# A change to a kernel

A Trainium2 kernel in Tile. Each change is traced through the code before it is run; then its result is given, and at the end why.

## The inputs

From the reference program:

~~~python
D_MODEL = 1024
BATCH = 1
SEQ = 2048
DEPTH = 1
DEC_BATCH = 1
DEC_SEQ = 2048
PAST_LEN = 128
HEAD_DIM = 64
N_HEADS = 8
N_KV_HEADS = 2
Q_PER_KV = N_HEADS // N_KV_HEADS
ATTN_WIDTH = N_HEADS * HEAD_DIM
KV_WIDTH = N_KV_HEADS * HEAD_DIM
N_FGROUPS = 8
FGROUP_DIM = 64
F_WIDTH = N_FGROUPS * FGROUP_DIM
MIX_WIDTH = ATTN_WIDTH + F_WIDTH
IN_WIDTH = ATTN_WIDTH + 2 * KV_WIDTH + ATTN_WIDTH + F_WIDTH + F_WIDTH
PLE_DIM = 256
GRID_W = 64
Q_BLOCK = 128
ROPE_THETA = 10000.0
EPS = 1e-6
kernel_name = "hybrid_gqa_fnet_encoder"
_drawn_inputs = setup_inputs
def setup_inputs(seed: int = 0) -> dict:
    key = jax.random.key(seed)
    ks = jax.random.split(key, 16)
    f32 = jnp.float32
    nrm = lambda k, shape, s: jax.random.normal(k, shape, f32) * s
    return {
        "x_prompt": nrm(ks[0], (BATCH, SEQ, D_MODEL), 1.0),
        "x_sample": nrm(ks[1], (DEC_BATCH, DEC_SEQ, D_MODEL), 1.0),
        "p_prompt": nrm(ks[2], (DEPTH, BATCH, SEQ, PLE_DIM), 1.0),
        "p_sample": nrm(ks[3], (DEPTH, DEC_BATCH, DEC_SEQ, PLE_DIM), 1.0),
        "g_norm": 1.0 + nrm(ks[4], (DEPTH, D_MODEL), 0.02),
        "w_in": nrm(ks[5], (DEPTH, D_MODEL, IN_WIDTH), D_MODEL ** -0.5),
        "g_q": 1.0 + nrm(ks[6], (DEPTH, HEAD_DIM), 0.02),
        "g_k": 1.0 + nrm(ks[7], (DEPTH, HEAD_DIM), 0.02),
        "w_fmix": nrm(ks[8], (DEPTH, N_FGROUPS, FGROUP_DIM, FGROUP_DIM), FGROUP_DIM ** -0.5),
        "w_out": nrm(ks[9], (DEPTH, MIX_WIDTH, D_MODEL), MIX_WIDTH ** -0.5),
        "g_ple": 1.0 + nrm(ks[10], (DEPTH, D_MODEL), 0.02),
        "w_ple_gate": nrm(ks[11], (DEPTH, D_MODEL, D_MODEL), D_MODEL ** -0.5),
        "w_ple": nrm(ks[12], (DEPTH, PLE_DIM, D_MODEL), PLE_DIM ** -0.5),
        "g_final": 1.0 + nrm(ks[13], (D_MODEL,), 0.02),
    }
def setup_inputs(seed=0):
    import zlib
    import numpy as np
    out = dict(_drawn_inputs(seed))
    spreads = {}
    factors = {'g_norm': 7.738,
     'g_q': 8.0,
     'g_k': 8.0,
     'g_ple': 64.0,
     'g_final': 7.503,
     'p_prompt': 2.987,
     'p_sample': 2.979,
     'w_ple_gate': 4.461,
     'w_ple': 2.982}
    for name, (base, spread) in spreads.items():
        noise = np.random.default_rng([zlib.crc32(name.encode()), seed]).standard_normal(out[name].shape)
        drawn = base * np.exp(spread * noise) if base else spread * noise
        out[name] = __import__('jax').numpy.asarray(drawn.astype(out[name].dtype))
    for name, factor in factors.items():
        out[name] = (out[name] * factor).astype(out[name].dtype)
    return out
~~~

## The kernel

This version passes the check below. Parts that the changes do not touch are left out, as marked.

~~~python
import math
from contextlib import ExitStack
import numpy as np
import concourse.bass as bass
import concourse.tile as tile
import concourse.bass_isa as bass_isa
from concourse import mybir
F32 = mybir.dt.float32
F16 = mybir.dt.float16
I32 = mybir.dt.int32
AF = mybir.ActivationFunctionType
ALU = mybir.AluOpType
AX = mybir.AxisListType
PSUM = bass.MemoryType.PSUM
SEQ = 2048
DM = 1024
NT = 16
# ... lines 18 to 20 left out
W_EXP = 14
# ... lines 22 to 36 left out
WHOLE = 2 * NT - 2
# ... lines 38 to 47 left out
def base_order():
    p = np.arange(64)
    order = np.zeros((NT, 128), int)
# ... lines 51 to 60 left out
def token_order():
    return base_order().reshape(2, NT // 2, 128).transpose(1, 0, 2).reshape(NT, 128)
def shape_constants():
    f = np.float32
    inv = (f(10000.0) ** (-np.arange(16, dtype=f) / f(16))).astype(f)
    row = np.repeat(np.arange(32, dtype=f), 64)
# ... lines 67 to 73 left out
    for t in range(1, 8):
        groups.append([t + 16 * i for i in range(4)] + [16 - t + 16 * i for i in range(4)])
# ... lines 76 to 89 left out
    def spectrum(g, tok):
# ... lines 91 to 93 left out
        mm = 128 - m if conj else m
        i, slot = (0, 1) if mm == 64 else (groups[g].index(mm), 0)
        sg = -1.0 if conj else 1.0
        for t in range(1, 8):
            a = 2 * np.pi * ((t * tok) % SEQ) / SEQ
            ev[2 * i + slot, t], od[2 * i + slot, t] = np.cos(a), np.sin(a)
            if mm not in (0, 64):
                ev[2 * i + 1, t], od[2 * i + 1, t] = sg * np.sin(a), -sg * np.cos(a)
        alt = (-1.0) ** ((tok + sg * -mm) // 128)
        if mm != 64:
            ev[i, 0], ev[8 + i, 0] = 1.0, alt
            if mm:
# ... lines 106 to 144 left out
class Build:
    def __init__(self, ctx, tc, a, y):
# ... lines 147 to 151 left out
        self.st = ep(tc.tile_pool(name="st", bufs=2))
        self.psF = ep(tc.tile_pool(name="psF", bufs=1, space=PSUM))
        self.psG = ep(tc.tile_pool(name="psG", bufs=2, space=PSUM))
        self.grouped, self.last_stores = False, nc.sync
# ... lines 156 to 162 left out
        self.qTd = [d(f"qTd{s}", (NT, 128, 8, 128), F16) for s in range(2)]
        self.kTd = [d(f"kTd{s}", (2, 128, NT // 2, 3, 128), F16) for s in range(2)]
        self.vd = [d(f"vd{s}", (2, 128, NT, 64), F32) for s in range(2)]
        self.gd = [d(f"gd{s}", (128, NT // 2, 512), F32) for s in range(2)]
        self.gxd = [d(f"gxd{s}", (64, EVEN), F32) for s in range(2)]
        self.gfd = [d(f"gfd{s}", (NT, 128, 512), F32) for s in range(2)]
        self.fod = [d(f"fod{s}", (NT, 128, 512), F32) for s in range(2)]
# ... lines 170 to 172 left out
    def bank(self):
        self.nx += 1
        if self.grouped:
            p, n = (self.psF, "ps_f") if self.psX is None else (self.psG, "ps_g")
        elif self.psX is not None and self.nx % 8 < 5:
            p, n = self.psX, "ps_x"
        else:
            p, n = (self.psF, "ps_f") if self.nx % (8 if self.psX is not None else 3) % 5 == 2 else (self.psG, "ps_g")
        return p.tile([128, 512], F32, name=n)
    def group_bank(self):
        p, n = (self.psX, "ps_x") if self.psX is not None else (self.psG, "ps_g")
        return p.tile([128, 512], F32, name=n)
    def defer(self, fn, first=False):
        if self.dq is None:
# ... lines 187 to 192 left out
        (self.d1 if first else self.dq).append(go)
        return tk
    def defer_slow(self, fn):
        if self.dq is None:
# ... lines 197 to 202 left out
        self.slow.append(go)
# ... lines 204 to 217 left out
    def after(self, ticket, more=0):
        while self.dq is not None and (ticket[0] is None or self.nflush <= ticket[0] + more):
# ... lines 220 to 222 left out
    def rsqrt(self, x, n, u="", e=None, st=None):
        st = st or self.st
        e = e or self.nc.vector
        tl = lambda m: st.tile([128, n], F32, name=f"rs{u}{n}_{m}", tag=f"rs{u}{n}_{m}", bufs=2)
        y, hx = tl("y"), tl("hx")
        e.tensor_scalar(out=y[:].bitcast(I32), in0=x.bitcast(I32), scalar1=-0.5, scalar2=float(0x5F3759DF),
                        op0=ALU.mult, op1=ALU.add)
        e.tensor_scalar(out=hx[:], in0=x, scalar1=-0.5, scalar2=None, op0=ALU.mult)
        for it in range(3):
            t, z = tl("t"), tl(f"z{it}")
# ... lines 233 to 235 left out
            w = z if it < 2 else tl("w")
            if e is self.nc.vector:
                e.scalar_tensor_tensor(out=w[:], in0=t[:], scalar=c, in1=y[:], op0=ALU.add, op1=ALU.mult)
            else:
                e.tensor_scalar(out=t[:], in0=t[:], scalar1=c, scalar2=None, op0=ALU.add)
                e.tensor_tensor(out=w[:], in0=t[:], in1=y[:], op=ALU.mult)
            if it == 2:
                e.tensor_tensor(out=z[:], in0=y[:], in1=w[:], op=ALU.add)
            y = z
        return y
    def pow2(self, name, m, exp):
        nc, st = self.nc, self.st
        mm = st.tile([128, 1], F32, name="p2_mm")
        nc.gpsimd.partition_all_reduce(mm[:], m, 128, bass_isa.ReduceOp.max)
        return self.pow2_all(name, mm, exp)
    def pow2_all(self, name, mm, exp):
        nc, st = self.nc, self.st
        p = st.tile([128, 1], F32, name="p2_p")
        nc.vector.tensor_scalar(out=p[:], in0=mm[:], scalar1=1e-30, scalar2=None, op0=ALU.max)
        nc.vector.tensor_scalar(out=p[:].bitcast(I32), in0=p[:].bitcast(I32), scalar1=0x7F800000,
                                scalar2=None, op0=ALU.bitwise_and)
        s = self.keep(name + "_s", [128, 1])
        i = self.keep(name + "_i", [128, 1])
        nc.vector.tensor_scalar(out=s[:].bitcast(I32), in0=p[:].bitcast(I32), scalar1=-1,
                                scalar2=(254 + exp) << 23, op0=ALU.mult, op1=ALU.add)
        nc.vector.tensor_scalar(out=i[:], in0=p[:], scalar1=2.0 ** -exp, scalar2=None, op0=ALU.mult)
        return s, i
    def scaled(self, name, ap, f):
        t = self.keep(name, [128, 1])
        self.nc.vector.tensor_scalar(out=t[:], in0=ap, scalar1=f, scalar2=None, op0=ALU.mult)
# ... lines 266 to 272 stand in the diff
        e = w[:, :EVEN].rearrange("p (h c) -> p h c", c=33)[:, :, 1:32]
        o = w[:, EVEN:].rearrange("p (h c) -> p h c", c=31)
        g.tensor_tensor(out=e, in0=e, in1=o, op=ALU.add)
        g.scalar_tensor_tensor(out=o, in0=o, scalar=-2.0, in1=e, op0=ALU.mult, op1=ALU.add)
    def weights(self, blocks, stage, ahead):
        nc, st = self.nc, self.st
        sl = {}
        def load(i):
            if i < 8 * len(blocks):
                _, src, cols, _, _ = blocks[i // 8]
                sl[i] = stage(i % 8, cols)
                nc.sync.dma_start(sl[i], src[i % 8 * 128:(i % 8 + 1) * 128, :])
        for i in range(ahead):
            load(i)
            yield "loaded" if i == 7 else 0.0
        for b, (name, src, cols, g, dest) in enumerate(blocks):
            mx = st.tile([128, 8], F32, name="w_mx")
            for k in range(8):
                if name == "f":
                    self.fold_cols(sl[8 * b + k])
                nc.vector.tensor_reduce(out=mx[:, k:k + 1], in_=sl[8 * b + k], op=ALU.max, axis=AX.X,
                                        apply_absolute_value=True)
                yield 0.0
            if g is not None:
                m2 = st.tile([128, 8], F32, name="w_m2")
                nc.vector.tensor_tensor(out=m2[:], in0=mx[:], in1=g[:], op=ALU.mult)
                mx = m2
            m1 = st.tile([128, 1], F32, name="w_m1")
            nc.vector.tensor_reduce(out=m1[:], in_=mx[:], op=ALU.max, axis=AX.X, apply_absolute_value=True)
            mm = st.tile([128, 1], F32, name="p2_mm")
            nc.gpsimd.partition_all_reduce(mm[:], m1[:], 128, bass_isa.ReduceOp.max)
            if name == "ga":
                nc.gpsimd.tensor_tensor(out=m1[:], in0=m1[:], in1=mm[:], op=ALU.add)
            yield 0.0
            s, i = self.pow2_all("w_" + name, mm, W_EXP)
            self.sc[name] = i
            if g is not None:
                gs = st.tile([128, 8], F32, name="w_gs")
# ... lines 311 to 313 left out
            for k in range(8):
                w = sl.pop(8 * b + k)
                f = gs[:, k:k + 1] if g is not None else s[:]
                nc.scalar.activation(dest[:, 0, k, :], w, AF.Copy, scale=f)
                nc.vector.scalar_tensor_tensor(out=dest[:, 1, k, :], in0=w, scalar=f, in1=dest[:, 0, k, :],
                                               op0=ALU.mult, op1=ALU.subtract)
                del w
                load(8 * b + k + ahead)
                yield "split" if k == 7 else 0.0
    def weights_far(self, specs, pool):
        nc, st = self.nc, self.st
# ... lines 325 to 337 left out
        for j, (w, k) in enumerate(slices):
            load(j + AH)
            nc.vector.tensor_reduce(out=mx[:, w, k:k + 1], in_=sl.pop(j)[:], op=ALU.max, axis=AX.X,
                                    apply_absolute_value=True)
            yield
        for w, (_, _, g) in enumerate(specs):
            if g is not None:
                nc.vector.tensor_tensor(out=mx[:, w], in0=mx[:, w], in1=g[:], op=ALU.mult)
        m, mm, p = [st.tile([128, n], F32, name=f"wf_{x}", bufs=1) for x in ("m", "mm", "p")]
        nc.vector.tensor_reduce(out=m[:], in_=mx[:], op=ALU.max, axis=AX.X, apply_absolute_value=True)
        nc.gpsimd.partition_all_reduce(mm[:], m[:], 128, bass_isa.ReduceOp.max)
# ... lines 349 to 351 left out
        nc.vector.tensor_scalar(out=p[:], in0=mm[:], scalar1=1e-30, scalar2=None, op0=ALU.max)
        nc.vector.tensor_scalar(out=p[:].bitcast(I32), in0=p[:].bitcast(I32), scalar1=0x7F800000,
                                scalar2=None, op0=ALU.bitwise_and)
        nc.vector.tensor_scalar(out=s[:].bitcast(I32), in0=p[:].bitcast(I32), scalar1=-1,
                                scalar2=(254 + W_EXP) << 23, op0=ALU.mult, op1=ALU.add)
        nc.vector.tensor_scalar(out=i[:], in0=p[:], scalar1=2.0 ** -W_EXP, scalar2=None, op0=ALU.mult)
        f = {}
        for w, (name, src, g) in enumerate(specs):
# ... lines 360 to 364 left out
            if g is not None:
# ... lines 366 to 369 left out
        yield
        for j, (w, k) in enumerate(slices):
            load(j + len(slices) + AH)
            x = sl.pop(j + len(slices))
            o = pool.tile([128, 2, 512], F16, name="w_o", tag="w2k", bufs=self.nw2k)
            nc.scalar.activation(o[:, 0, :], x[:], AF.Copy, scale=f[w, k])
            nc.vector.scalar_tensor_tensor(out=o[:, 1, :], in0=x[:], scalar=f[w, k], in1=o[:, 0, :],
                                           op0=ALU.mult, op1=ALU.subtract)
            nc.sync.dma_start(self.wd[specs[w][0]][:, :, k, :], o[:])
            yield
    def embed_rows(self, pool):
        nc, st = self.nc, self.st
        src = [self.a[n].rearrange("a o (t r) d -> r (a o t) d", t=NT) for n in ("p_prompt", "p_sample")]
        self.ptd = nc.dram_tensor("ptd", (2 * NT, 128, 4, 128), F16, kind="Internal").ap()
        self.pb = self.keep("pb", [128, 2 * NT])
        tl = {}
        def load(i):
            if i < NT:
# ... lines 388 to 415 stand in the diff
            nc.sync.dma_start(self.ptd[2 * i:2 * i + 2].rearrange("t p k r -> p t k r"), pT[:])
            del x, hl, pT
    def transpose_hl(self, hl, out):
        self.nc.sync.dma_start_transpose(out.rearrange("p b k r -> p (b k) r"), hl[:].rearrange("p b c -> p (b c)"))
    def mm(self, ps, lhs, rhs, n=512, ks=8):
        i = 0
        for k in range(ks):
            for ia, ib in SPLIT3:
                self.nc.tensor.matmul(ps, lhs(ia, k), rhs(ib, k), start=(i == 0), stop=(i == 3 * ks - 1))
                i += 1
            if k + 1 < ks:
                yield 3 * n / 2400
        yield 3 * n / 2400
    def load_dft1x(self, pool, dma):
        self.dft1x = pool.tile([128, 5, 64], F32, name="dft1x", bufs=1)
        dma(self.dft1x[:], self.a["c_dft1"][1:6, :, :64].rearrange("v p c -> p v c"))
    def setup(self, tmp):
        nc, a = self.nc, self.a
# ... lines 434 to 448 left out
    def setup2(self, tmp):
        nc, a, st = self.nc, self.a, self.st
        self.gqk = []
        for n in ("g_q", "g_k"):
            gb = self.gb[n]
            m = st.tile([128, 1], F32, name="g_m")
            nc.vector.tensor_reduce(out=m[:], in_=gb[:], op=ALU.max, axis=AX.X, apply_absolute_value=True)
# ... lines 456 to 464 left out
            self.gqk.append(t)
    def channel_map(self, pool):
        nc, a = self.nc, self.a
        tl = lambda n, *s: pool.tile(list(s), F32, name=n, tag="w2k", bufs=self.nw2k)
        m12, wf = tl("m12", 64, 4, 128), tl("wfm", 64, 8, 64)
        bd = [tl("bd", 128, 512) for _ in range(2)]
# ... lines 471 to 485 left out
    def scales(self):
        st = self.st
# ... lines 488 to 509 left out
    def scales3(self):
        for n in ("pg0", "pg1"):
            self.sc["h_" + n] = self.scaled("h_" + n, self.sc[n][:], 0.5 / U_SC)
        for n in ("wp0", "wp1"):
            h = self.scaled("h_" + n, self.sc[n][:], 0.5 * 2.0 ** -W_EXP)
            self.sc["p_" + n] = self.keep("p_" + n, [128, 2 * NT])
            self.nc.vector.tensor_scalar(out=self.sc["p_" + n][:], in0=self.pb[:], scalar1=h[:], scalar2=None,
                                         op0=ALU.mult)
    def xrow(self, s, t):
        v = self.a["x_prompt" if s == 0 else "x_sample"]
        return v.rearrange("o (t r) d -> t (o r) d", t=NT)[t]
    def project(self, P, PU, W, early, later, wkv, wq, wf, wgf, wga, bg, mid):
        nc, st = self.nc, self.st
        CH, NC = 2, NT // 2
# ... lines 524 to 527 left out
        X, SU, R, HL, U, Z, QN, T1, QS, VL, RT, PQ, PK, KD, KS = ({} for _ in range(15))
        stores, stores_next = [], []
        ok = lambda j: j is not None and 0 <= j < n
# ... lines 531 to 539 left out
        def load_x(i, tt):
# ... lines 541 to 543 left out
                X.setdefault(i, []).append(x)
        def sq_u(i):
            SU[i] = st.tile([128, CH], F32, name="n_su", bufs=3)
            for tt in range(CH):
                j = P.tile([128, 2 * DM], F16, name="jk", tag="sq", bufs=1)
                nc.scalar.activation(j[:, :DM], X[i][tt][:], AF.Square, accum_out=SU[i][:, tt:tt + 1])
# ... lines 550 to 553 left out
        def newton(iq, iu, sq):
            ms = P.tile([128, 11 * CH], F32, name="n_ms", bufs=2)
            q, u = ms[:, :10 * CH].rearrange("p (t h) -> p t h", t=CH), ms[:, 10 * CH:]
            if sq is not None:
                ss = P.tile([128, CH, 10], F32, name="q_ss", bufs=2)
                nc.vector.tensor_reduce(out=ss[:], in_=sq[:], op=ALU.add, axis=AX.X)
                for m, sl, _, _ in heads:
                    nc.vector.tensor_scalar(out=q[:, :, sl], in0=ss[:, :, sl], scalar1=self.sc["ms_" + m][:],
                                            scalar2=EPS, op0=ALU.mult, op1=ALU.add)
            else:
                nc.vector.memset(ms[:, :10 * CH], 1.0)
            if iu is not None:
                nc.vector.tensor_scalar(out=u, in0=SU.pop(iu)[:], scalar1=1.0 / DM / U_SC ** 2,
                                        scalar2=EPS / U_SC ** 2, op0=ALU.mult, op1=ALU.add)
            else:
                nc.vector.memset(u, 1.0)
            r = self.rsqrt(ms[:], 11 * CH, "q", st=P)
            if iu is not None:
                R[iu] = r[:, 10 * CH:]
            if sq is not None:
# ... lines 574 to 579 left out
        def hi_u(i):
            HL[i] = []
            for tt in range(CH):
                hl = PU.tile([128, 2, DM], F16, name="hl", bufs=2)
                nc.scalar.activation(hl[:, 0, :], X[i][tt][:], AF.Copy, scale=R[i][:, tt:tt + 1])
                HL[i].append(hl)
        def lo_u(i, tt):
# ... lines 587 to 591 left out
            nc.vector.scalar_tensor_tensor(out=hl[:, 1, :], in0=X[i][tt][:], scalar=R[i][:, tt:tt + 1],
                                           in1=hl[:, 0, :], op0=ALU.mult, op1=ALU.subtract)
            self.transpose_hl(hl, uc[:, tt])
            if tt == 1:
                del X[i], HL[i], R[i]
        def mm_q(i, tt):
            PQ[i, tt] = self.bank()
            uc = U[i]
            self.drain(self.mm(PQ[i, tt][:], lambda b, k: uc[:, tt, b, k, :], lambda b, k: W["q"][:, b, k, :]))
        def mm_kv(i, tt):
            PK[i, tt] = self.bank()
            uc = U[i]
            self.drain(self.mm(PK[i, tt][:, :256], lambda b, k: uc[:, tt, b, k, :], lambda b, k: W["kv"][:, b, k, :],
                               256))
        def mm_tile(i, tt):
            s, c = steps[i]
            t = c * CH + tt
            if tt == 0:
                Z[i] = (P.tile([128, CH, 10, 64], F32, name="z", bufs=2),
                        P.tile([128, CH, 2, 64], F32, name="vs", bufs=2))
            z, vs = Z[i]
            if (i, tt) not in PQ:
                mm_q(i, tt)
                mm_kv(i, tt)
            pq, pkv = PQ.pop((i, tt)), PK.pop((i, tt))
            nc.scalar.activation(z[:, tt, 0:8, :], v3(pq[:]), AF.Copy)
            nc.scalar.activation(z[:, tt, 8:10, :], v3(pkv[:, 0:128]), AF.Copy)
            nc.scalar.activation(vs[:, tt], v3(pkv[:, 128:256]), AF.Copy, scale=V_SC)
# ... lines 620 to 627 stand in the diff
            QN[i] = qn = P.tile([128, CH, 10, 64], F32, name="qn", bufs=1)
            nc.gpsimd.tensor_tensor(out=qn[:], in0=Z[i][0][:], in1=rs[:].unsqueeze(3).to_broadcast([128, CH, 10, 64]),
                                    op=ALU.mult)
            T1[i] = t1 = P.tile([128, CH, 10, 64], F32, name="t1", bufs=2)
            rt = RT[i]
            for _, sl, nh, g in heads:
                nc.gpsimd.tensor_tensor(out=t1[:, :, sl, :], in0=qn[:, :, sl, :],
                                        in1=rt[:, g, :, 0:64].unsqueeze(2).to_broadcast([128, CH, nh, 64]),
                                        op=ALU.mult)
            del Z[i]
        def rope_q(i):
            qn, t1, rt = QN.pop(i), T1[i], RT.pop(i)
            t2 = P.tile([128, CH, 10, 64], F32, name="t2", bufs=1)
            r5 = lambda ap: ap.rearrange("p h (a b c) -> p h a b c", a=2, b=2)
            for _, sl, nh, g in heads:
                for tt in range(CH):
                    gv = rt[:, g, tt, 64:128].rearrange("p (a b c) -> p a b c", a=2, b=2)
                    for b in range(2):
# ... lines 646 to 649 left out
            nc.gpsimd.tensor_tensor(out=t1[:], in0=t1[:], in1=t2[:], op=ALU.add)
# ... lines 651 to 664 left out
        def lo_q(i):
# ... lines 666 to 676 left out
            for tt in range(CH):
# ... lines 678 to 680 left out
                stores_next.append(lambda t=t, qT=qT: self.last_stores.dma_start(self.qTd[s][t], qT[:]))
# ... lines 682 to 684 left out
            stores_next.append(lambda: self.last_stores.dma_start(self.kTd[s][:, :, c].rearrange("v p y r -> p v y r"), kT[:]))
        def sweep_part(us):
            while us > 0 and sweeps:
                try:
                    us -= next(sweeps[0])
                    if done:
                        done.append(True)
# ... lines 692 to 695 left out
                except StopIteration:
                    del sweeps[0]
        sweeps, done = [], []
        UF, FT, FS = {}, {}, {}
        def fold_u(i, h):
            FT[h] = P.tile([128, CH, 512], F32, name="f_t", tag="t2", bufs=1)
            x = lambda b: U[i][:, :, b, 4 * h:4 * h + 4, :].rearrange("p t k r -> p t (k r)")
            nc.gpsimd.tensor_tensor(out=FT[h][:], in0=x(0), in1=x(1), op=ALU.add)
        def fold_s(i, h):
            x = FT.pop(h)
            FS[h] = P.tile([128, 2, 512], F32, name="f_s", tag="sq", bufs=1)
            for y, op in enumerate((ALU.add, ALU.subtract)):
# ... lines 708 to 711 left out
            o = lambda b: UF[i][:, :, b, 4 * h:4 * h + 4, :].rearrange("p y k r -> p y (k r)")
            x = FS.pop(h)
            nc.scalar.activation(o(0), x[:], AF.Copy)
            nc.vector.tensor_tensor(out=o(1), in0=x[:], in1=o(0), op=ALU.subtract)
        folds = lambda i: ok(i) and steps[i][1] > 0
        def append(i):
            sweeps.append(self.sweep_chunk(*steps[i], U.pop(i), UF, i, P, self.WF))
        def make_u(i, iq=None):
            sq = square_z(iq) if iq is not None else None
            rs = newton(iq, i, sq)
            hi_u(i)
            for tt in range(CH):
                lo_u(i, tt)
            if iq is not None:
                norm_q(iq, rs)
        def until(g, word):
            while next(g) != word:
# ... lines 729 to 734 stand in the diff
                load_rope(i - 1)
            stores, stores_next = stores_next, []
            for f in stores:
# ... lines 738 to 745 stand in the diff
                rope_q(i - 2)
            rs = None
            if ok(i - 1) or ok(i + 2):
                rs = newton(i - 1 if ok(i - 1) else None, i + 2 if ok(i + 2) else None, sq)
            if ok(i):
                mm_tile(i, 0)
            if ok(i):
                sweep_part(4.0)
                VL.pop((i, 0))()
                sweep_part(4.0)
            if ok(i - 1):
                norm_q(i - 1, rs)
            if folds(i):
                fold_u(i, 0)
                fold_s(i, 0)
                fold_u(i, 1)
                sweep_part(8.0)
# ... lines 763 to 766 left out
            sweep_part(1000.0 if i < n else (6.0, 9.0, 5.0, 100.0)[i - n])
            if ok(i + 2):
                hi_u(i + 2)
                for tt in range(CH):
                    lo_u(i + 2, tt)
            if ok(i + 4):
                load_x(i + 4, 1)
            if ok(i - 2):
                hi_q(i - 2)
            if ok(i):
                mm_tile(i, 1)
                append(i)
            if ok(i + 3):
                sq_u(i + 3)
            if i == n - 3:
                early()
            if i == n:
                later()
# ... lines 785 to 794 stand in the diff
                next(g)
        both(load_x, 0)
        until(wkv, "loaded")
        some(wq, 5)
        sq_u(0)
        newton(None, 0, None)
        hi_u(0)
        some(wkv, 3)
        both(lo_u, 0)
        until(wq, "loaded")
        both(load_x, 1)
        until(wkv, "split")
        both(mm_kv, 0)
        until(wf, "loaded")
        sq_u(1)
        some(wq, 9)
        newton(None, 1, None)
        until(wq, "split")
# ... lines 813 to 827 left out
        VL.pop((0, 0))()
        VL.pop((0, 1))()
# ... lines 830 to 839 left out
        for tt in range(CH):
            VL.pop((1, tt))()
        some(wga, 9)
        append(0)
# ... lines 844 to 846 left out
        for f in stores_next:
            f()
        del stores_next[:]
# ... lines 850 to 864 left out
        append(1)
        done.append(True)
# ... lines 867 to 871 left out
    def sweep_f(self, s, c, uc, UF, i, pool, W):
# ... lines 873 to 877 left out
        def out(ps):
            F.append(w2k("ft"))
            nc.scalar.activation(F[-1][:], ps[:], AF.Copy, scale=self.sc["inv_f"][:])
# ... lines 881 to 914 left out
        else:
            for tt in range(CH):
                ps = self.bank()
                yield from self.mm(ps[:], lambda b, k: uc[:, tt, b, k, :], lambda b, k: W["f"][:, b, k, :])
                out(ps)
        for tt in range(CH):
            t = c * CH + tt
            ps = self.bank()
            yield from self.mm(ps[:], lambda b, k: uc[:, tt, b, k, :], lambda b, k: W["gf"][:, b, k, :])
# ... lines 924 to 927 left out
    def sweep_ga(self, s, c, uc, pool, W):
# ... lines 929 to 932 left out
        for r in range(4):
            ps = self.bank()
            yield from self.mm(ps[:, :n], lambda b, k: W["ga"][:, b, k, r * 128:(r + 1) * 128],
                               lambda b, k: uc[:, :, b, k, :], n)
            gt = w2k("gat")
            def more(r=r, gt=gt):
                nc.vector.tensor_reduce(out=self.tmax[s][:, c * 4 + r:c * 4 + r + 1], in_=gt[:, :n], op=ALU.max,
                                        axis=AX.X, apply_absolute_value=True)
                nc.gpsimd.dma_start(self.agd[s][1, r * 128:(r + 1) * 128, c * n:(c + 1) * n], gt[:, :n])
            self.silu2(gt[:, :n], ps[:, :n], self.sc["h_ga"], w2k("th"), more)
    def silu2(self, out, z, half, th, then):
        nc = self.nc
        n = out.shape[-1]
        nc.scalar.activation(th[:, :n], z, AF.Tanh, scale=half[:])
        self.defer(lambda: nc.vector.scalar_tensor_tensor(out=out, in0=th[:, :n], scalar=1.0, in1=z,
                                                          op0=ALU.add, op1=ALU.mult), True)
# ... lines 949 to 957 left out
    def fourier2(self, pool, hook):
# ... lines 959 to 968 left out
        (C, G), X, GF, todo = self.F0, {}, {}, []
# ... lines 970 to 972 left out
        def load_g(t):
# ... lines 974 to 976 left out
            if t % 8 == 0:
                X[t] = w2k("g_in")
                nc.sync.dma_start(X[t][0:64, :EVEN], self.gxd[t // 8])
# ... lines 980 to 993 left out
        def mix(t, fT, fx):
            fo = [w2k("fo") for _ in range(2)]
            for y in (1, 0):
                ps = self.bank()
                x = fx if y else None
                for b, (v, _, h) in enumerate(CHB):
                    if v == y:
                        sl = slice(64 * h[0], 64 * h[-1] + 64)
                        nc.tensor.matmul(ps[:, sl], fT[:, b, :], self.bd[:, y, sl], start=h[0] == 0 or x is None,
                                         stop=x is None,
                                         skip_group_check=True)
                for b in range(3 if x is not None else 0):
# ... lines 1006 to 1013 left out
            def both():
                for y in range(2):
                    nc.vector.tensor_tensor(out=fo[y][:], in0=ps[:], in1=fo[1][:],
                                            op=ALU.subtract if y else ALU.add)
                    nc.gpsimd.tensor_tensor(out=fo[y][:], in0=fo[y][:], in1=GF.pop((t, y))[:], op=ALU.mult)
            def fin():
                for y in range(2):
                    c = 2 * (t % 8) + y
                    nc.vector.tensor_reduce(out=self.fmax[t // 8][:, c:c + 1], in_=fo[y][:], op=ALU.max,
                                            axis=AX.X, apply_absolute_value=True)
# ... lines 1024 to 1036 left out
        for n, t in enumerate(BLOCKS):
# ... lines 1038 to 1041 left out
            g, c, gx = G.pop(t), C.pop(t), X.pop(t, None)
# ... lines 1043 to 1045 left out
            for i in range(2):
                ps = self.bank()
                bs = [b for b in range(5) if CHB[b][0] == i]
                for j, b in enumerate(bs):
                    o, e = ps[:, j * 128:(j + 1) * 128], EVEN * i + CHB[b][1]
                    last = gx is None or i > 0
# ... lines 1052 to 1054 left out
                nc.scalar.activation(fT[:, bs[0]:bs[-1] + 1, :],
                                     ps[:, :128 * len(bs)].rearrange("p (r d) -> p r d", d=128),
                                     AF.Copy, scale=self.sc["h_gf"][:])
# ... lines 1058 to 1061 left out
                if u is not None:
                    yield u
            if t % 8 == 0:
# ... lines 1065 to 1072 left out
                nc.scalar.activation(fx[:], ps[:, :384].rearrange("p (r d) -> p r d", d=128), AF.Copy,
                                     scale=self.sc["h_gf"][:])
# ... lines 1075 to 1078 left out
    def unit_order(self):
        units = []
        for s in range(2):
            a, b = [[(s, kv, t) for t in range(NT)] for kv in range(2)]
            head, tail = (a[:LAG], []) if s else ([], b[NT - LAG:])
            a, b = a[len(head):], b[:NT - len(tail)]
# ... lines 1085 to 1088 left out
    def attention(self, kvp):
        nc, st = self.nc, self.st
# ... lines 1091 to 1093 left out
        kt, vt, Q, P, O, MX, ACC, AT, M4, S, MR, AR = ({} for _ in range(12))
# ... lines 1095 to 1103 left out
        def load_v(s, kv):
            for b in range(2):
                v = kvp.tile([128, 8, 64], F32, name=f"v{kv}", bufs=2)
                nc.sync.dma_start(v[:], self.vd[s][kv][:, 8 * b:8 * b + 8])
# ... lines 1108 to 1117 left out
        def scores(u, j):
# ... lines 1119 to 1130 left out
            for e in range(2):
                nc.scalar.activation(p[:, e, :], S[u][e][:], AF.Exp, scale=self.sc["s_scale"][:])
            if j == 1:
                ACC[u] = pool.tile([128, 2, 512], F32, name="acc", bufs=2)
                nc.gpsimd.tensor_tensor(out=ACC[u][:], in0=P[u, 0][:], in1=p[:], op=ALU.add)
            elif j > 1:
                nc.gpsimd.tensor_tensor(out=ACC[u][:], in0=ACC[u][:], in1=p[:], op=ALU.add)
            if j == 7:
                acc, AR[u] = ACC.pop(u), pool.tile([128, 2, 512], F16, name="acc_h", bufs=1)
                nc.gpsimd.tensor_tensor(out=acc[:, 0, :], in0=acc[:, 0, :], in1=acc[:, 1, :], op=ALU.add)
                nc.gpsimd.tensor_copy(AR[u][:, 0, :], acc[:, 0, :])
                nc.gpsimd.tensor_tensor(out=AR[u][:, 1, :], in0=acc[:, 0, :], in1=AR[u][:, 0, :], op=ALU.subtract)
                del Q[u], S[u]
                if u == last[s, kv]:
                    for b in range(2):
                        del kt[s, kv, b]
        def maxima(u, k, first=False):
            s, kv, t = units[u]
            h, half = k // 2, k % 2
            if first:
                ps = [self.psX.tile([128, 512], F32, name="ps_x")[:] for _ in range(2)]
            else:
                pm = self.psM.tile([128, 1024], F32, name="ps_m")
                ps = [pm[:, c * 512:(c + 1) * 512] for c in range(2)]
            for c in range(2):
                sl = slice(64 * c, 64 * c + 64)
                nc.tensor.matmul(ps[c], Q[u][0][sl, h, :], kt[s, kv, half][sl, :, 0, :], start=True, stop=True)
# ... lines 1158 to 1164 stand in the diff
                nc.vector.reduce_max(MX[u][:, h, half, c:c + 1], x, axis=AX.X)
            if k < 7:
                return
            mx = MX.pop(u)
            m = st.tile([128, 4], F32, name="a_m4", bufs=2)
            nc.vector.tensor_reduce(out=m[:], in_=mx[:].rearrange("p h a b -> p h (a b)"), op=ALU.max, axis=AX.X)
            M4[u] = m
        def negate(u):
            m = M4.pop(u)
            nc.scalar.activation(nm[:].rearrange("p h (e c) -> p e h c", e=2)[:, :, :, 0],
                                 m[:].unsqueeze(1).to_broadcast([128, 2, 4]), AF.Copy, scale=-1.0 / K_ONE)
        def max_rows(u):
            MR[u] = mr = kvp.tile([128, 4, 128], F16, name="mr", bufs=1)
            nc.sync.dma_start_transpose(mr[:], nm[:].rearrange("p h c -> p (h c)"))
        def pv(u, j0):
            s, kv, t = units[u]
            if j0 == 0:
# ... lines 1182 to 1190 left out
            if j0 + PVG == 8:
                if u == last[s, kv]:
                    for b in range(2):
                        del vt[s, kv, b]
                AT[u] = at = pool.tile([128, 2, 128], F32, name="at", bufs=2)
                nc.scalar.activation(at[:].rearrange("p c q -> p (c q)"), o, AF.Copy, scale=self.sc["a_scale"][:])
                del O[u]
# ... lines 1198 to 1203 left out
        def divide(u, r):
# ... lines 1205 to 1209 left out
            def store():
                nc.sync.dma_start(self.agd[s][0, kv * 256:(kv + 1) * 256, t * 128:(t + 1) * 128].rearrange(
                    "(c p) q -> p c q", p=128), at[:])
                self.passed.add((s, kv, t))
            self.defer(store)
# ... lines 1215 to 1261 left out
                    max_rows(u + 1)
                if u > 0:
                    ps = self.bank()
                    sums(u - 1, ps[:, 0:256])
                    divide(u - 1, ps[:, 0:256])
            heavy = (g - 1) % PVG == PVG - 1 and 0 <= g - 1 < 8 * n
            if heavy:
                self.run_slow(1 if j else 2)
                pv((g - 1) // 8, (g - 1) % 8 - PVG + 1)
            yield 0 if heavy else RATE if g >= 8 * n // 2 else 1 if g > FIRST else SLOW
    def mix_max(self, s, m):
        nc = self.nc
        nc.vector.tensor_reduce(out=m[:, 0:1], in_=self.tmax[s][:], op=ALU.max, axis=AX.X)
        nc.vector.tensor_reduce(out=m[:, 1:2], in_=self.vmax[s][:], op=ALU.max, axis=AX.X)
        nc.vector.tensor_reduce(out=m[:, 2:3], in_=self.fmax[s][:], op=ALU.max, axis=AX.X)
    def mix_scale(self, s, mm):
        nc, st = self.nc, self.st
# ... lines 1279 to 1285 stand in the diff
    def mix(self, s, out):
        nc, st = self.nc, self.st
        m = self.small.tile([128, 64], F32, name="mx4", bufs=1)
        nc.gpsimd.memset(m[:], 0.0)
        yield from self.after(self.defer(lambda: self.mix_max(s, m)))
        ps = self.bank()
        nc.tensor.matmul(ps[0:64, 0:128], m[:], self.ident[:], start=True, stop=True)
        r, mm = [st.tile([128, 4], F32, name=f"mx4{b}", bufs=1) for b in "rs"]
        nc.vector.memset(r[:], 0.0)
        nc.vector.tensor_reduce(out=r[0:64, 0:1], in_=ps[0:64, 0:128], op=ALU.max, axis=AX.X)
        nc.vector.tensor_scalar(out=m[:], in0=self.ident[:, 0:64], scalar1=r[:, 0:1], scalar2=None, op0=ALU.mult)
        yield from self.after([self.nflush])
        ps = self.bank()
        for e in range(2):
            nc.tensor.matmul(ps[64 * e:64 * e + 64, 0:64], self.ones[:], m[:], start=True, stop=True)
        nc.vector.tensor_copy(mm[:, 0:3], ps[:, 0:3])
        yield None
        yield from self.after(self.defer(lambda: out.append(self.mix_scale(s, mm))))
    def outp(self, pool0, ow, open_pool):
        nc, st = self.nc, self.st
        N2 = 2 * NT
        yv = [self.y[s].rearrange("o (t r) d -> t (o r) d", t=NT) for s in range(2)]
        X, M, PT, HT, IN, TK, TM = ({} for _ in range(7))
        ok = lambda t: 0 <= t < N2
        def load(t):
            ag = pool0.tile([128, 3, 4, 128], F32, name="ag", bufs=1)
            IN[t] = ag
            d = self.agd[t // NT].rearrange("a (k p) c -> a p k c", p=128)[:, :, :, t % NT * 128:(t % NT + 1) * 128]
            return [
                lambda: nc.sync.dma_start(ag[:, 0], d[0]),
                lambda: nc.sync.dma_start(ag[:, 2], d[1]),
                lambda: nc.sync.dma_start(ag[:, 1].rearrange("p k q -> p (k q)"), self.fod[t // NT][t % NT]),
# ... lines 1318 to 1321 left out
        def load_x(t):
            X[t] = pool.tile([128, DM], F32, name="h", bufs=4)
            nc.sync.dma_start(X[t][:], self.xrow(t // NT, t % NT))
        def split(t):
            ag = IN.pop(t)[:, 0:2].rearrange("p a k q -> p (a k) q")
            msc = mix[t // NT][0]
# ... lines 1328 to 1330 left out
            nc.scalar.activation(mh[:, 0], ag, AF.Copy, scale=msc[:])
            turn = lambda b: nc.sync.dma_start_transpose(fT[:, b], mh[:, b, 4:8, :].rearrange("p k q -> p (k q)"))
            turn(0)
            def low():
# ... lines 1335 to 1337 left out
            return self.defer_slow(low)
# ... lines 1339 to 1341 left out
        def out1(t, n):
            mh, fT = M[t]
            def fin(ps):
                x = X[t]
                nc.vector.scalar_tensor_tensor(
                    out=x[:, n * 512:(n + 1) * 512], in0=ps[:], scalar=mix[t // NT][1][n][:],
                    in1=x[:, n * 512:(n + 1) * 512], op0=ALU.mult, op1=ALU.add)
            return (lambda b, k: mh[:, b, k, :] if k < 4 else fT[:, b, k - 4, :],
                    lambda b, k: ow[f"wo{n}"][b][:, k, :], fin)
        def out3(t, n):
            hT = HT[t]
            def fin(ps):
                sl = slice(n * 512, (n + 1) * 512)
                th = pool.tile([128, 512], F32, name="th", bufs=1)
                nc.scalar.activation(th[:], ps[:], AF.Tanh, scale=self.sc[f"h_pg{n}"][:])
                x, h = X[t], self.sc[f"p_wp{n}"][:, t:t + 1]
                def products():
                    pp = self.bank()
                    self.drain(self.mm(pp[:], lambda b, k: PT[t][:, 2 * b + k, :], lambda b, k: wp[n][:, b, k, :],
                                       ks=2))
                    def last():
                        nc.vector.scalar_tensor_tensor(out=pp[:], in0=th[:], scalar=1.0, in1=pp[:], op0=ALU.add,
                                                       op1=ALU.mult)
                        nc.vector.scalar_tensor_tensor(out=x[:, sl], in0=pp[:], scalar=h, in1=x[:, sl],
                                                       op0=ALU.mult, op1=ALU.add)
                    nonlocal ticket
                    ticket = TK[t] = self.defer(last)
                return products
# ... lines 1370 to 1386 stand in the diff
                    yield us
# ... lines 1388 to 1393 stand in the diff
                yield 1.48
        def end(more):
            if more is not None:
                todo.append(more)
                yield from embed()
        def halves(up, low):
            i = n = 0
            for k in range(8):
                for ia, ib in SPLIT3:
                    for g, sl, a, z in ((up, slice(0, 64), i == 0, False), (low, slice(64, 128), False, i == 23)):
                        if g is not None:
                            nc.tensor.matmul(g[0][:], g[1](ia, k)[sl], g[2](ib, k)[sl], start=a, stop=z,
                                             skip_group_check=True)
                    i += 1
                    if i in STOPS:
                        yield 0.216 * (i - n)
                        n = i
                        yield from embed(i >= 18)
            yield from self.after(ticket)
            n = self.nflush
            more = low[3](low[0]) if low is not None else None
            yield 0.216 * (24 - STOPS[-1])
            yield from end(more)
            if self.dq is not None and self.nflush == n:
                yield None
        def square(t, u, ss):
# ... lines 1420 to 1423 left out
            nc.scalar.activation(sq, X[t][:], AF.Square, accum_out=ss[:, u:u + 1])
        def norm(ss, t):
            ms = st.tile([128, 2], F32, name="h_ms")
            e = nc.vector if self.dq is None or t == 0 else nc.gpsimd
            e.tensor_scalar(out=ms[:], in0=ss[:], scalar1=1.0 / DM, scalar2=EPS, op0=ALU.mult, op1=ALU.add)
            r = self.rsqrt(ms[:], 2, "h", e)
            q = st.tile([128, 1], F32, name="h_r")
            e.tensor_scalar(out=q[:], in0=r[:, 0:1], scalar1=U_SC, scalar2=None, op0=ALU.mult)
            return q, r
        def out4(t, r):
            x = X.pop(t)
            def fin():
                last = t == N2 - 1
                for i in range(1 + last):
# ... lines 1438 to 1440 left out
                    (nc.sync if last else nc.gpsimd).dma_start(yv[t // NT][t % NT][:, sl], x[:, sl])
            return self.defer_slow(fin)
        def out2(t, q):
            hl = pool.tile([128, 2, DM], F16, name="h_hl", bufs=1)
            HT[t] = hT = pool.tile([128, 2, 8, 128], F16, name="hT", bufs=2)
            x = X[t]
            nc.scalar.activation(hl[:, 0, :], x[:], AF.Copy, scale=q[:])
# ... lines 1448 to 1456 left out
        def ready(t):
            while not self.passed.issuperset((t // NT, kv, t % NT) for kv in range(2)):
                yield None
        def prep(t):
# ... lines 1461 to 1464 left out
            if t == NT // 2:
# ... lines 1466 to 1469 left out
            tm.append(split(t))
# ... lines 1471 to 1476 left out
        def poll():
            while due and (self.dq is None or self.nflush >= due[0][0]):
# ... lines 1479 to 1484 left out
        def middle(t):
            q = r = None
            ss = st.tile([128, 2], F32, name="h_ss")
            if not (ok(t) and ok(t - 2)):
                nc.gpsimd.memset(ss[:], 1.0)
            if ok(t - 2):
# ... lines 1491 to 1495 left out
            if ok(t):
# ... lines 1497 to 1499 left out
            def late():
# ... lines 1501 to 1503 left out
                if ok(t):
                    tk[t] = out2(t, q)
                if ok(t - 2):
                    t4[t - 2] = out4(t - 2, r)
            due.append((self.nflush + (4 if t else 1), late))
            if self.dq is None:
# ... lines 1510 to 1527 left out
        for t in range(N2 + 2):
            pr = prep(t + 1) if ok(t + 1) else iter(())
            if ok(t):
# ... lines 1531 to 1536 left out
            if ok(t - 1):
# ... lines 1538 to 1541 left out
            if ok(t - 1):
                yield from along(slot(out3(t - 1, 1), t >= WHOLE), pr)
            if ok(t + 1):
                if ok(t - 3):
# ... lines 1546 to 1552 left out
    def interleave(self, att, fill, total, steps):
        budget, done, n, live = 0.0, 0.0, float(steps), True
        self.dq = []
        for share in att:
# ... lines 1557 to 1560 left out
            while budget > 0 and live:
# ... lines 1562 to 1566 left out
                if us is None:
# ... lines 1568 to 1574 left out
    def run(self):
# ... lines 1576 to 1580 left out
        with pool("psA", 5, space=PSUM) as self.psX, pool("A", side="right") as A:
            with pool("A1", side="right") as A1:
# ... lines 1583 to 1602 left out
                def places(tags):
                    slots = [(tag, n, m, j, i) for i, (tag, n, m) in enumerate(tags) for j in range(m)]
                    def stage(k, cols):
# ... lines 1606 to 1609 left out
                        if j == m - 1:
                            del held[tag, i]
# ... lines 1612 to 1651 left out
        def fill():
            self.nw2k = NW
            self.small = C0 = fill_stack.enter_context(pool("C0", side="right"))
            with pool("B", side="right") as B:
# ... lines 1656 to 1667 left out
                def hook(n=1):
                    calls.append(n)
# ... lines 1670 to 1733 left out
~~~

## The check

Each version is built for the chip and then run in the instruction-level simulator with its race detector on. The run must end, and the outputs must be finite and agree with the reference within bounds. A version can fail by a data race, a semaphore race, a deadlock, NaN or inf, wrong values, a read of memory that it has not written, or a refusal by the build. The simulator fills memory that was never written with NaN and refuses most reads of bytes that still belong to an earlier tile. Tile gives a tile its slot at its first write; tiles of one tag take their slots in the order in which the code first writes them, while other ready work may be reordered; a deadlock over slots is found when the kernel is built.

## Change 1, to the kernel above

~~~diff
--- before.py
+++ after.py
@@ -266,7 +266,7 @@
         return t
     def mul1(self, name, a, b):
         t = self.keep(name, [128, 1])
-        self.nc.vector.tensor_tensor(out=t[:], in0=a, in1=b, op=ALU.mult)
+        self.nc.vector.tensor_scalar(out=t[:], in0=a, scalar1=b, scalar2=None, op0=ALU.mult)
         return t
     def fold_cols(self, w):
         g = self.nc.vector
@@ -388,28 +388,36 @@
                 tl[i] = pool.tile([128, 2, 256], F32, name="p_in", tag="w2k", bufs=self.nw2k)
                 j = 2 * i % NT
                 nc.sync.dma_start(tl[i][:], src[2 * i // NT][:, j:j + 2, :])
+        def scale(i):
+            x, b = tl[i], self.pb[:, 2 * i:2 * i + 2]
+            nc.vector.tensor_reduce(out=b, in_=x[:], op=ALU.max, axis=AX.X, apply_absolute_value=True)
+            nc.vector.tensor_scalar(out=b, in0=b, scalar1=1e-30, scalar2=None, op0=ALU.max)
+            nc.vector.tensor_scalar(out=b.bitcast(I32), in0=b.bitcast(I32), scalar1=0x7F800000,
+                                    scalar2=None, op0=ALU.bitwise_and)
+            f = st.tile([128, 2], F32, name="p_f", bufs=2)
+            nc.vector.tensor_scalar(out=f[:].bitcast(I32), in0=b.bitcast(I32), scalar1=-1,
+                                    scalar2=(254 + W_EXP) << 23, op0=ALU.mult, op1=ALU.add)
+            fs[i] = f
+        fs = {}
         load(0)
         yield
         load(1)
         yield
+        scale(0)
+        yield
         for i in range(NT):
             load(i + 2)
-            x, b = tl.pop(i), self.pb[:, 2 * i:2 * i + 2]
-            nc.vector.tensor_reduce(out=b, in_=x[:], op=ALU.max, axis=AX.X, apply_absolute_value=True)
-            nc.vector.tensor_scalar(out=b, in0=b, scalar1=1e-30, scalar2=None, op0=ALU.max)
-            nc.vector.tensor_scalar(out=b.bitcast(I32), in0=b.bitcast(I32), scalar1=0x7F800000,
-                                    scalar2=None, op0=ALU.bitwise_and)
-            f = st.tile([128, 2], F32, name="p_f")
-            nc.vector.tensor_scalar(out=f[:].bitcast(I32), in0=b.bitcast(I32), scalar1=-1,
-                                    scalar2=(254 + W_EXP) << 23, op0=ALU.mult, op1=ALU.add)
-            yield
+            x, f = tl.pop(i), fs.pop(i)
             hl = pool.tile([128, 2, 2, 256], F16, name="p_hl", tag="w2k", bufs=self.nw2k)
             for t in range(2):
                 nc.scalar.activation(hl[:, t, 0, :], x[:, t, :], AF.Copy, scale=f[:, t:t + 1])
             yield
+            if i + 1 < NT:
+                scale(i + 1)
             for t in range(2):
                 nc.vector.scalar_tensor_tensor(out=hl[:, t, 1, :], in0=x[:, t, :], scalar=f[:, t:t + 1],
                                                in1=hl[:, t, 0, :], op0=ALU.mult, op1=ALU.subtract)
+            yield
             pT = pool.tile([128, 2, 4, 128], F16, name="p_T", tag="w2k", bufs=self.nw2k)
             nc.sync.dma_start_transpose(pT[:].rearrange("p t k r -> p (t k) r"), hl[:].rearrange("p t b c -> p (t b c)"))
             yield
@@ -620,8 +628,11 @@
             def late():
                 nc.vector.tensor_reduce(out=self.vmax[s][:, t:t + 1], in_=pkv[:, 128:256], op=ALU.max, axis=AX.X,
                                         apply_absolute_value=True)
-                stores_next.append(lambda: nc.sync.dma_start(
-                    self.vd[s][:, :, t, :].rearrange("v p d -> p v d"), vs[:, tt]))
+                store = lambda: nc.sync.dma_start(self.vd[s][:, :, t, :].rearrange("v p d -> p v d"), vs[:, tt])
+                if i < 2:
+                    stores_next.append(store)
+                else:
+                    store()
             VL[i, tt] = late
         def norm_q(i, rs):
             rope_tables(i)
@@ -729,6 +740,10 @@
                 pass
         def iteration(i):
             nonlocal stores, stores_next
+            if ok(i - 1) and i > 2:
+                VL.pop((i - 1, 1))()
+            if i == n + 3:
+                self.last_stores = nc.gpsimd
             if ok(i + 4):
                 load_x(i + 4, 0)
             if ok(i - 1):
@@ -738,8 +753,6 @@
                 f()
             del stores[:]
             sq = square_z(i - 1) if ok(i - 1) else None
-            if ok(i - 1) and i > 2:
-                VL.pop((i - 1, 1))()
             if ok(i - 3):
                 lo_q(i - 3)
             if ok(i - 2):
@@ -785,10 +798,6 @@
             if i == n + 3:
                 self.drain(bg)
                 self.drain(self.ahead)
-                self.last_stores = nc.gpsimd
-                for f in stores_next:
-                    f()
-                del stores_next[:]
         both = lambda f, i: [f(i, tt) for tt in range(CH)]
         def some(g, k):
             for _ in range(k):
@@ -1158,7 +1167,7 @@
             if k == 0:
                 MX[u] = st.tile([128, 4, 2, 2 if first else 1], F32, name="a_mx", tag=f"a_mx{int(first)}", bufs=2)
                 if first:
-                    nc.gpsimd.memset(MX[u][:], -3e38)
+                    nc.vector.memset(MX[u][:], -3e38)
             if first:
                 yield
             for c, x in enumerate(ps if first else [pm[:]]):
@@ -1279,7 +1288,7 @@
         b = st.tile([128, 1], F32, name="mxb")
         nc.vector.tensor_scalar(out=b[:], in0=mm[:, 0:1], scalar1=mm[:, 1:2], scalar2=self.sc["a_bound"][:],
                                 op0=ALU.mult, op1=ALU.mult)
-        nc.vector.tensor_tensor(out=b[:], in0=b[:], in1=mm[:, 2:3], op=ALU.max)
+        nc.vector.tensor_scalar(out=b[:], in0=b[:], scalar1=mm[:, 2:3], scalar2=None, op0=ALU.max)
         sc, inv = self.pow2_all(f"mix{s}", b, W_EXP)
         iv = [self.mul1(f"mixo{s}{n}", inv[:], self.sc[f"wo{n}"][:]) for n in range(2)]
         return sc, iv
@@ -1370,17 +1379,17 @@
             return (lambda b, k: hT[:, b, k, :], lambda b, k: ow[f"pg{n}"][b][:, k, :], fin)
         def slot(up, whole):
             low = held.pop() if held else None
-            if low is not None and (low[4] or whole):
+            def seen():
                 j = st.tile([128, 1], F32, name="seen")
                 nc.vector.tensor_copy(j[:], low[0][:, 0:1])
+            if low is not None and low[4] and not whole:
+                seen()
             if up is not None and not whole:
                 up = (self.group_bank(), *up, not started)
                 started.append(True)
                 held.append(up)
                 yield from halves(up, low)
                 return
-            if low is not None:
-                yield from halves(None, low)
             if up is not None:
                 ps = self.group_bank()
                 for i, us in enumerate(self.mm(ps[:], up[0], up[1])):
@@ -1388,6 +1397,9 @@
                     yield from embed(i >= 6)
                 yield from self.after(ticket)
                 yield from end(up[2](ps))
+            if low is not None:
+                seen()
+                yield from halves(None, low)
         def embed(now=False):
             if todo and (now or self.dq is None or self.step % 8 in (1, 2, 7)):
                 todo.pop()()
~~~

### Trace

1. The hunks, in the diff's order.
- `mul1`: `tensor_tensor` becomes `tensor_scalar` with `b` as a `[128,1]` pointer scalar, VectorE, SBUF.
- `embed_rows`: the scale computation moves into `scale(i)` and runs one trip ahead. It touches `self.pb` columns, tag `p_f` (bufs=2), tag `w2k` and the positions of the yields.
- `late`: for `i >= 2` the `vd` store is issued at once instead of through `stores_next`. It touches `vs` (bufs=2).
- `iteration` head: `VL.pop((i - 1, 1))()` moves to the top, and `last_stores = nc.gpsimd` is set at the top of trip n+3.
- The old `VL.pop` place is removed.
- The end of trip n+3 loses the `last_stores` assignment and the flush of `stores_next`.
- `maxima`: the memset of `MX[u]` moves from GpSimd to VectorE.
- `mix_scale`: max against `mm[:, 2:3]` as a pointer scalar.
- `slot`: `seen` becomes a function. `halves(None, low)` moves after the whole group. It touches the banks `ps_g`/`ps_x`, `held`, `todo` and `X`.

2. `mul1` and `mix_scale`. The callers shown pass `inv[:]` and `self.sc[f"wo{n}"][:]`, both `[128,1]` operands in `keep` tiles. `mm[:, 2:3]` is fp32 SBUF, written by `nc.vector.tensor_copy(mm[:, 0:3], ps[:, 0:3])`. Each operand is one fp32 value per partition, so the results are the same numbers. The `MX` memset targets an `st` tile in SBUF and is written before `reduce_max` on the same engine, a dependency Tile tracks.

3. `embed_rows` by hand.
- Start: `load(0)`, `load(1)`, then `scale(0)` reads `tl[0]` and writes `pb[:, 0:2]` and `fs[0]`.
- Trip 0: `load(2)`, pop `tl[0]` and `fs[0]`, high halves, `scale(1)` reads `tl[1]` (still in `tl`), low halves read `fs[0]`.
- Trip 7: `scale(8)` writes `pb[:, 16:18]`.
- Trip 15: `i + 1 < NT` is false, and `fs[15]` came from trip 14.
All 32 columns of `pb` are written. Can `p_f` run out? `f(i+1)` is first written while `f(i)` still has readers, so two are live. `f(i+2)` is written in trip i+1, after the low halves of trip i, and `bufs=2` covers this. The yield count goes from 2+3·16=50 to 3+3·16=51 on the printed lines, and `self.drain(bg)` finishes any remainder.

4. The `vd` store moves earlier. `vs[:, tt]` is written by `nc.scalar.activation(vs[:, tt], ...)` in `mm_tile` before `VL[i, tt] = late` exists. The store therefore reads written bytes. `VL[(i-1, 1)]` is set by `mm_tile(i-1, 1)` near the end of trip i-1, so the pop at the head of trip i finds it under the unchanged condition. The earlier read of `pkv` only frees its bank sooner. With n steps, the last `vd` stores are issued in trips n-1 (tt 0) and n (tt 1).

5. The removed flush: do any stores stay in `stores_next` for ever? `lo_q(i - 3)` runs under `ok(i - 3)`, last at i = n+2, where it appends the `qTd` and `kTd` stores of step n-1. Trip n+3 existed before, since its branch drained `bg`. At its top, `stores, stores_next = stores_next, []` takes those stores and `for f in stores` issues them, now on GpSimd because the lambdas read `self.last_stores` at call time. Within trip n+3, `ok(n)` is false for `lo_q`, and `late` no longer appends. On the printed lines the list is empty at the end. Lines 651 to 664 (`hi_q`) are left out; it runs under `ok(i - 2)`, last at n+1. Both sides of `qT`/`qTd` are F16 plain copies, legal on the GpSimd queue.

6. `slot`, which calls see `whole`? `WHOLE = 2 * NT - 2 = 30`. The printed call is `slot(out3(t - 1, 1), t >= WHOLE)`; the other three calls of a trip are in left-out lines. Before t = 30 each call holds its group in `held` and finishes the previous one. The first call with `whole` true pops the last held group as `low`. After that `held` stays empty, because `held.append` is only on the non-whole branch. The reorder therefore acts on one call, or on a call with `up` None.

7. The non-whole path. Before: `seen` if `low[4] or whole`. Now: `seen` if `low[4] and not whole`. With `whole` false these agree. With `up` None and `whole` false, `seen()` may run twice or once more than before. It reads `low[0][:, 0:1]`, which the `up` half already wrote with `start=a` at i == 0, on all partitions. The tag `seen` has two slots and no reader, so it frees at once.

8. The transition call: does the whole group depend on `low`'s `fin`? The new order is `ps = self.group_bank()`, 24 matmuls, `up[2](ps)`, then `seen()`, `halves(None, low)`, `low[3](low[0])`. If the order of a trip is out1(t,0), out1(t,1), out3(t-1,0), out3(t-1,1), then at t = 30 `low` is out3(28,1) and `up` is out1(30,0). These touch `X[28]` and `X[30]`, which are disjoint. The operands `mh`, `fT` of tile 30 do not come from tile 28. Both `fin`s are still traced before `slot` returns, so code after the call sees the same state. Lines 1531 to 1541, which fix the pairing, are left out. In any pairing of neighbours, `up`'s matmul operands were already needed by the `up` half before `low`'s `fin` on the non-whole path (`halves(up, low)` runs `low[3]` last). So `up`'s matmuls cannot need `low`'s result.

9. Banks. `group_bank` gives `ps_g` (bufs=2) when `psX` is None. In that case `low[0]` holds one slot and the whole group's `ps` takes the other, the same two-live pattern that `halves(up, low)` has; with `psX` set, `ps` is a `ps_x` tile instead. `products` takes `self.bank()`, which is `ps_f` when grouped and `psX` is None, a separate tag. The previous `ps_g` tile was read by a `fin` traced earlier, so the slot frees without a cycle. The accumulation in `low[0]` stays open across the whole group. The Trainium skill, "PSUM — Partial Sum Buffer", states that a first matmul clears the written-bits only over its own bank. Two live PSUM tiles never share a bank, so `start=True` on `ps` leaves `low[0]`'s bits set.

10. Row tiles. The upper-half writes (rows 0:64) and the lower-half writes (rows 64:128) into `low[0]` come from different row tiles. The same page warns that these collide in one bank unless synchronised. `seen()` still stands directly before `halves(None, low)`: its read waits for the upper-half writes, and the lower-half writes wait for the read. The full-row group writes another bank.

11. `todo` and `th` (bufs=1). If `up` is an out3, `end` appends `products` and calls `embed()`. In `halves(None, low)`, `embed(i >= 18)` forces the pop, and `self.after(ticket)` then waits on the updated `ticket` before `low[3]` writes `th` again. That depends on `STOPS` holding a value of at least 18; `STOPS` is left out. A pending `products` from before the call is popped by `embed(i >= 6)` in the whole loop, ahead of `self.after(ticket)` and `up[2](ps)`.

12. Weighing. No fault is established. The riskiest access is the delayed lower-half accumulation into `low[0]`, closed by `seen()` before `halves(None, low)` and by the separate bank from `self.group_bank()`. The next risk is the dropped flush, closed by the swap at the head of trip n+3. Some doubt stays with the left-out callers of `slot` and `hi_q`. The forecast is a pass.

Verdict before the run: it passes the check (chance of passing: 77 in 100).

### Result

The version passed the check.

## Why change 1 passed

A near version failed with a data race:

~~~text
PsumBankConflict: PSUM bank conflict (core 0): PE WRITE(ps_g_28549) and the earlier PE WRITE(ps_g_28549) both use PSUM bank 2, partitions 0-31, and nothing orders them: the earlier instruction is PE instruction #32396 and engine PE is only synchronized with PE instructions through #32284. PSUM collision: two Tensor Engine matmuls from different row tiles (stationary operands at SBUF partitions 0 and 64, tiling mode 64x128) write the same PSUM bank quadrant (partitions 0-127 and 0-127) without ordering. The PE array runs different row tiles of one tiling mode concurrently; on trn2 this is NRT error 1004 (PSUM_COLLISION) at 4 or more fp32 columns per matmul and silently wrong sums at 1-2 colum [cut]
~~~

From that version to this one:

~~~diff
--- before.py
+++ after.py
@@ -1380,7 +1380,9 @@
         def slot(up, whole):
             low = held.pop() if held else None
-            if low is not None and low[4]:
+            def seen():
                 j = st.tile([128, 1], F32, name="seen")
                 nc.vector.tensor_copy(j[:], low[0][:, 0:1])
+            if low is not None and low[4] and not whole:
+                seen()
             if up is not None and not whole:
                 up = (self.group_bank(), *up, not started)
@@ -1397,4 +1399,5 @@
                 yield from end(up[2](ps))
             if low is not None:
+                seen()
                 yield from halves(None, low)
         def embed(now=False):
~~~

The fragile place is in `slot`. The bank `low[0]` takes upper-half matmuls (`slice(0, 64)`) in one call and lower-half matmuls (`slice(64, 128)`) in the next. The Trainium skill, "PSUM — Partial Sum Buffer", states that TensorE writes from different row tiles into one bank and quadrant collide unless synchronised. The message states the same rule.

On the non-whole path only the group with `low[4]` set gets the `seen` read, and the runs accept that. The kernel before the change also read `low[0]` when `whole` was true. The near version tests `low[4]` alone and has no read before `halves(None, low)`. It failed with two PE writes to `ps_g_28549`, bank 2, with stationary operands at partitions 0 and 64. These are likely an upper-half write and a lower-half write of the held group at the first whole call. The message names #32396 as the earlier write, with PE synchronised only through #32284.

The intervening full-row group in another bank likely stood between the pair and did not order it. The added `seen()` directly before `yield from halves(None, low)` does: `nc.vector.tensor_copy(j[:], low[0][:, 0:1])` waits for the earlier writes, and the later writes wait for it. The pass is a simulator result; the chip is not run.

The trace in hindsight. The forecast was right. Step 10 decided it: it named the row-tile collision in `low[0]` and closed it with `seen()` before `halves(None, low)`, the line the near version lacks. Step 3's count is right: the printed old loop has 3 yields per trip and the new one also 3, and nothing after the `ptd` store yields, so 50 and 51 hold. 

Steps 5, 6, 8 and 11 rested on left-out lines (`hi_q`, the callers of `slot`, `STOPS`), and step 8's call order was a guess. The pass settles these doubts in the simulator: the dropped flush loses no store, and `th` and `todo` stay ordered.

To carry over. When a held PSUM bank gets matmuls from stationary partitions 0 and 64 in separate calls and the second call moves, check that the read of that bank which ordered them still stands between the two sets on every path that had it. A full-row matmul group into another bank likely does not supply that order.
